# A change to a kernel

A Trainium2 kernel in raw Bass. Each change is traced through the code before it is run; then its result is given, and at the end why.

## The inputs

From the reference program:

~~~python
D_MODEL = 1024
BATCH = 1
SEQ = 2048
DEPTH = 1
DEC_BATCH = 1
DEC_SEQ = 64
PAST_LEN = 512
CHUNK = 64
EPS = 1e-6
GLA_HEADS = 4
GLA_DK = 64
GLA_DV = 128
GLA_KW = GLA_HEADS * GLA_DK
GLA_VW = GLA_HEADS * GLA_DV
GLA_RANK = 16
GLA_TAU = 16.0
POOL_WINDOWS = (2, 4, 8, 16)
POOL_GROUPS = 4
POOL_GW = 128
POOL_W = POOL_GROUPS * POOL_GW
POOL_BUF = 15
GDN_HEADS = 4
GDN_DK = 128
GDN_DV = 128
GDN_KW = GDN_HEADS * GDN_DK
GDN_VW = GDN_HEADS * GDN_DV
CONV_W = 4
GDN_CONV_CH = 2 * GDN_KW + GDN_VW
N_BRANCH = 3
SPLIT_SIZES = (GLA_KW, GLA_KW, GLA_VW, GLA_RANK, GLA_VW,
               POOL_W, POOL_W,
               GDN_CONV_CH, GDN_HEADS, GDN_HEADS, GDN_VW,
               N_BRANCH * D_MODEL)
D_IN = sum(SPLIT_SIZES)
kernel_name = 'hybrid_gla_pool_gdn_stream_step'
_drawn_inputs = setup_inputs
def setup_inputs(seed: int = 0) -> dict:
    key = jax.random.key(seed)
    ks = jax.random.split(key, 24)
    f32 = jnp.float32
    def nrm(k, shape, scale):
        return jax.random.normal(k, shape, f32) * scale
    dt = jnp.exp(jax.random.uniform(ks[21], (DEPTH, GDN_HEADS), f32, math.log(1e-3), math.log(1e-1)))
    return {
        'x_prompt': nrm(ks[0], (BATCH, SEQ, D_MODEL), 1.0),
        'x_sample': nrm(ks[1], (DEC_BATCH, DEC_SEQ, D_MODEL), 1.0),
        'state_gla': nrm(ks[2], (DEPTH, DEC_BATCH, GLA_HEADS, GLA_DK, GLA_DV), 0.3),
        'state_gdn': nrm(ks[3], (DEPTH, DEC_BATCH, GDN_HEADS, GDN_DK, GDN_DV), 0.1),
        'cache_gdn_conv': nrm(ks[4], (DEPTH, DEC_BATCH, CONV_W - 1, GDN_CONV_CH), 1.0),
        'cache_pool': nrm(ks[5], (DEPTH, DEC_BATCH, POOL_BUF, POOL_W), 1.0),
        'norm_pre': 1.0 + nrm(ks[6], (DEPTH, D_MODEL), 0.05),
        'w_in': nrm(ks[7], (DEPTH, D_MODEL, D_IN), D_MODEL ** -0.5),
        'gla_wf2': nrm(ks[8], (DEPTH, GLA_RANK, GLA_KW), GLA_RANK ** -0.5),
        'gla_bf': nrm(ks[9], (DEPTH, GLA_KW), 0.1),
        'gla_norm': 1.0 + nrm(ks[10], (DEPTH, GLA_VW), 0.05),
        'gla_wo': nrm(ks[11], (DEPTH, GLA_VW, D_MODEL), GLA_VW ** -0.5),
        'pool_w': nrm(ks[12], (DEPTH, POOL_GROUPS, POOL_GW, POOL_GW), POOL_GW ** -0.5),
        'pool_scale': 1.0 + nrm(ks[13], (DEPTH, POOL_W), 0.1),
        'pool_wo': nrm(ks[14], (DEPTH, POOL_W, D_MODEL), POOL_W ** -0.5),
        'gdn_conv': nrm(ks[15], (DEPTH, CONV_W, GDN_CONV_CH), CONV_W ** -0.5),
        'gdn_a_log': jnp.log(jax.random.uniform(ks[16], (DEPTH, GDN_HEADS), f32, 1.0, 16.0)),
        'gdn_dt_bias': dt + jnp.log(-jnp.expm1(-dt)),
        'gdn_norm': 1.0 + nrm(ks[17], (DEPTH, GDN_VW), 0.05),
        'gdn_wo': nrm(ks[18], (DEPTH, GDN_VW, D_MODEL), GDN_VW ** -0.5),
        'w_out': nrm(ks[19], (DEPTH, D_MODEL, D_MODEL), D_MODEL ** -0.5),
        'norm_post': 1.0 + nrm(ks[20], (DEPTH, D_MODEL), 0.05),
    }
def setup_inputs(seed=0):
    import zlib
    import numpy as np
    out = dict(_drawn_inputs(seed))
    spreads = {}
    factors = {}
    for name, (base, spread) in spreads.items():
        noise = np.random.default_rng([zlib.crc32(name.encode()), seed]).standard_normal(out[name].shape)
        drawn = base * np.exp(spread * noise) if base else spread * noise
        out[name] = jnp.asarray(drawn.astype(out[name].dtype))
    for name, factor in factors.items():
        out[name] = (out[name] * factor).astype(out[name].dtype)
    return out
~~~

## The kernel

This version passes the check below. Parts that the changes do not touch are left out, as marked.

~~~python
from contextlib import ExitStack
import concourse.bass as bass
from concourse import mybir
F32 = mybir.dt.float32
F32R = mybir.dt.float32r
ALU = mybir.AluOpType
ACT = mybir.ActivationFunctionType
P = 128
DM = 1024
KD = DM // P
NP_ = 2048
NS_ = 64
NT = NP_ + NS_
TILES = 6
TW = NT // TILES
HEADS = 4
CHUNKS = NP_ // P
# ... lines 18 to 21 left out
ROW = NT + 2 * 15
# ... lines 23 to 40 left out
LATE_GATES = CHUNKS
HALF_TOKENS = NT // 2
EARLY_GATES = 24 - LATE_GATES
# ... lines 44 to 59 left out
def at_least(eng, sem, value):
    if isinstance(value, int) and value <= 0:
        return
    eng.wait_ge(sem, value)
# ... lines 64 to 66 left out
    def add(self, semaphore):
        self.semaphores.append(semaphore)
        return semaphore
# ... lines 70 to 78 left out
def halves_packed(x, s):
    return x.rearrange("p h (m t) -> p h m t", t=s)
def column(tensor, n):
# ... lines 82 to 87 stand in the diff
        self.inputs = self.at(0, 2 * self.ROWS * P).rearrange("p (s r t) -> p s r t", s=2, t=P)
# ... lines 89 to 94 stand in the diff
        feat = d["feat"]
        sp.dma_start(self.inputs[:, p, :, 0:n], feat[:, R_GLA_K:R_END, bass.ds(c * P, n)]).then_inc(self.landed[p], 16)
        for half in range(2):
            rows = slice(HALF * half, HALF * half + HALF)
            sp.dma_start(self.q_pad[rows, p, half::2, 0:n],
                         feat[rows, R_GLA_Q:R_GLA_Q + 2, bass.ds(c * P, n)]).then_inc(self.landed[p], 16)
class BlockWeights:
    def __init__(self, nc, context, held):
        def sb(name, shape, dt=F32):
            return context.enter_context(nc.sbuf_tensor(name, shape, dt))
        self.raw = sb("w_raw", [P, 2, DM])
# ... lines 106 to 108 left out
        self.zero_set = held.add(nc.alloc_semaphore("zero_set"))
        self.landed = [held.add(nc.alloc_semaphore(f"w_landed{p}")) for p in range(2)]
        self.high_ready = held.add(nc.alloc_semaphore("w_high"))
        self.split_ready = held.add(nc.alloc_semaphore("w_split"))
# ... lines 113 to 124 left out
MIDDLE = PROJ_TILES // 2
PROJ_W = 416
MIDDLE_PART = HALF_TOKENS - MIDDLE * PROJ_W
# ... lines 128 to 133 left out
class Halves:
# ... lines 135 to 140 left out
    def tile(self, k, t):
        if t == MIDDLE:
            at = self.starts[0] + k * HALF_TOKENS + MIDDLE * PROJ_W
            step = self.starts[1] - self.starts[0] - MIDDLE * PROJ_W
            return bass.AP(self.words[:, :].tensor, at, [[self.row, P], [step, 2], [1, MIDDLE_PART]])
        half, start = (0, t * PROJ_W) if t < MIDDLE else (1, MIDDLE_PART + (t - MIDDLE - 1) * PROJ_W)
# ... lines 147 to 149 left out
def norm_pieces(t):
# ... lines 151 to 154 left out
    if end > middle:
        first = max(start, middle)
# ... lines 157 to 168 left out
def project_phase(nc, d, hi, lo, consts, weights, first):
    with ExitStack() as ctx, Held(nc) as held:
        def sb(name, shape, dt=F32):
            return ctx.enter_context(nc.sbuf_tensor(name, shape, dt))
        def sem(name):
            return held.add(nc.alloc_semaphore(name))
        w_hi, w_lo = weights.hi, weights.lo
        rows = [0, 2 * ROW, 3 * ROW, 3 * ROW + 2 * SIG_W, 3 * ROW + 2 * SIG_W + 4 * P]
        X = first.at(rows[0], rows[1]).rearrange("p (s t) -> p s t", s=2)
        T = first.at(rows[1], rows[2])
# ... lines 179 to 182 left out
        IN = 4
        x_in = [X[:, 1, 0:DM], X[:, 1, DM:2 * DM], T[:, 0:DM], T[:, DM:2 * DM]]
        x_scaled = [Y[:, 0, 0:DM], Y[:, 0, DM:2 * DM]]
        gain = first.at(rows[2], rows[2] + DM)
# ... lines 187 to 203 left out
        gain_landed = sem("gain_landed")
        x_landed = [sem(f"x_landed{b}") for b in range(IN)]
# ... lines 206 to 240 left out
        squares_ready = sem("squares_ready")
        norm_ready = sem("norm_ready")
        qkv_ready = sem("qkv_ready")
# ... lines 244 to 250 stand in the diff
            @block.gpsimd
            def _(pool):
                nc.gpsimd.memset(weights.zero[:, :], 0.0).then_inc(weights.zero_set, 1)
# ... lines 254 to 578 left out
            def _(dve):
# ... lines 580 to 588 left out
                def low(t):
                    dve.wait_ge(hi_ready, t + 1)
                    for half, cols, own in norm_pieces(t):
                        last = nc.vector.tensor_tensor(lo[half][:, :, cols], turned[:, t % 2, :, own],
# ... lines 593 to 620 left out
                for c in range(CHUNKS + 1):
                    at = slice(c * P, c * P + (P if c < CHUNKS else NS_))
# ... lines 623 to 716 left out
                def conv(j, p, stored=None):
# ... lines 718 to 726 left out
                    if stored is not None:
                        dve.wait_ge(qkv_stored[p], stored)
# ... lines 729 to 747 left out
                def conv_norm(j, p):
                    dve.wait_ge(norm_ready, j + 1)
                    nc.vector.tensor_tensor(Y[:, p, 0:NT], Y[:, p, 0:NT], T[:, 0:NT],
                                            ALU.mult).then_inc(qkv_ready, 1)
# ... lines 752 to 774 left out
                nc.vector.memset(first.q_pad[0:HALF, :, 1::2, :], 0.0)
                nc.vector.memset(first.q_pad[HALF:P, :, 0::2, :], 0.0).then_inc(first.pad_set, 1)
            @block.sync
            def _(sp):
                def load_x(t):
# ... lines 780 to 787 stand in the diff
                    weights.load(sp, d, f, f)
                for t in range(IN, norm_tiles):
# ... lines 790 to 810 left out
                def store(dst, row, ready, count, stored):
                    sp.wait_ge(ready, count)
                    sp.dma_start(dst, row).then_inc(stored, 16)
# ... lines 814 to 862 left out
                with sp.Fori(0, EARLY_GATES // 2 - 2) as i:
                    for p in (1, 0):
                        load_next(i * 2 + (F_GATE + 3 - p), p)
                        sp.wait_ge(act_free, i * (2 * PROJ_TILES) + (A_GATE + 2 - p) * PROJ_TILES)
                        sp.dma_start(gates[:, bass.ds(i * 2 + (1 - p), 1)].rearrange("p a n -> p (a n)"),
                                     Y[:, p, 0:NT]).then_inc(gate_stored[p], 16)
                for p in range(2):
                    sp.wait_ge(qkv_stored[p], 6 * 16)
                first.load(sp, d, CHUNKS, 0, NS_)
                first.load(sp, d, 0, 1)
                for n in range(EARLY_GATES - 4, EARLY_GATES - 2):
                    p = 1 - n % 2
                    store(gates[:, n], Y[:, p, 0:NT], act_free, (A_GATE + n + 1) * PROJ_TILES, gate_stored[p])
                    load_next(F_LATE - 2 + n - (EARLY_GATES - 4), 1 - (n - (EARLY_GATES - 4)))
                for n, tiles, p in ((0, (3, 6), 1), (1, (3, 5), 0), (1, (5, 6), 0)):
                    at = slice(tiles[0] * TW, tiles[1] * TW)
                    store(gates[:, EARLY_GATES - 2 + n, at], Y[:, p, at], act_free,
# ... lines 880 to 887 stand in the diff
    with ExitStack() as ctx, Held(nc) as held:
        def sb(name, shape, dt=F32):
            return ctx.enter_context(nc.sbuf_tensor(name, shape, dt))
        def bank(name, shape=(P, HEADS, P)):
            return ctx.enter_context(nc.psum_tensor(name, list(shape), F32))
# ... lines 893 to 896 left out
        inputs, q_pad, in_landed, pad_set = first.inputs, first.q_pad, first.landed, first.pad_set
# ... lines 898 to 906 left out
        X = sb("X", [P, HEADS, HALF])
# ... lines 908 to 928 left out
        state, gla_state = sb("state", [P, HEADS, P]), sb("gla_state", [P, HEADS, P])
# ... lines 930 to 951 left out
        S = {n: held.add(nc.alloc_semaphore(n)) for n in PE_ + DVE_ + ACT_ + POOL_}
        z_ready = held.add(nc.alloc_semaphore("z_ready"))
        z_taken = held.add(nc.alloc_semaphore("z_taken"))
        xt_products = held.add(nc.alloc_semaphore("xt_products"))
        xt_updated = held.add(nc.alloc_semaphore("xt_updated"))
        x_turned = held.add(nc.alloc_semaphore("x_turned"))
        x_taken = held.add(nc.alloc_semaphore("x_taken"))
        pairs_ready = held.add(nc.alloc_semaphore("pairs_ready"))
        pairs_masked = held.add(nc.alloc_semaphore("pairs_masked"))
        att_added = held.add(nc.alloc_semaphore("att_added"))
        h_landed = [held.add(nc.alloc_semaphore(f"h_landed{t}")) for t in range(3)]
        h_good = [held.add(nc.alloc_semaphore(f"h_good{t}")) for t in range(3)]
# ... lines 964 to 966 left out
        gate_ready = held.add(nc.alloc_semaphore("gate_ready"))
        gate_taken = held.add(nc.alloc_semaphore("gate_taken"))
        gate_stored = [held.add(nc.alloc_semaphore(f"late_gate_stored{p}")) for p in range(2)]
        row_landed = [held.add(nc.alloc_semaphore(f"row_landed{p}")) for p in range(2)]
        masks_landed = held.add(nc.alloc_semaphore("masks_landed"))
        eps_ready = held.add(nc.alloc_semaphore("eps_ready"))
        state_landed = held.add(nc.alloc_semaphore("state_landed"))
        state_zero = held.add(nc.alloc_semaphore("state_zero"))
        state_stored, out_stored, outg_stored = late.state_stored, late.out_stored, late.outg_stored
        feat, outs, gates = d["feat"], d["branch_out"], d["gates"]
        def now(eng, name, c):
            eng.wait_ge(S[name], c + (2 if name in EARLY else 1))
        def before(eng, name, c):
            assert name in EARLY, name
            eng.wait_ge(S[name], c + 1)
        def preload(eng, names):
            for name in names:
                if name in EARLY:
                    eng.sem_inc(S[name], 1)
# ... lines 986 to 991 left out
        with nc.Block() as block:
            @block.sync
            def _(sp):
                def load_rows(c, p, n=P):
                    g = feat[AT_G:AT_G + HEADS, R_GB, bass.ds(c * P, n)]
                    sp.dma_start(g_row[:, p, :, 0:n], g.rearrange("(a h) t -> a h t", a=1)
                                 .to_broadcast([P, HEADS, n])).then_inc(row_landed[p], 16)
                def load(c, p, n=P):
                    first.load(sp, d, c, p, n)
                    load_rows(c, p, n)
                def load_h(t):
                    cols = slice(t * TW, (t + 1) * TW)
                    for part, h in enumerate((h_hi, h_lo)):
                        sp.dma_start(h[:, :, cols].bitcast(F32), d["h_second"][:, part, :, cols]) \
# ... lines 1006 to 1011 stand in the diff
                        load_gate_w(c + 1, 0, next_half)
                    for T in range(TILES):
                        r, t = T // 3, T % 3
# ... lines 1015 to 1020 stand in the diff
                                     .rearrange("p a n -> p (a n)"), gate_row[:, T % 2]) \
                            .then_inc(gate_stored[T % 2], 16)
                        if T == 0 and next_half is not None:
                            sp.wait_ge(gate_w_split, c * 2 + F_LATE)
                            load_gate_w(c + 1, 1, next_half)
                def store(c, tok, n=P):
                    now(sp, "outg_ready", c)
                    sp.dma_start(outs[:, 0:4, bass.ds(tok * P, n)], out_sb[1][:, :, 0:n]).then_inc(outg_stored, 16)
                    now(sp, "out_ready", c)
                    sp.dma_start(outs[:, 8:12, bass.ds(tok * P, n)], out_sb[0][:, :, 0:n]).then_inc(out_stored, 16)
                def store_states(c, gdn, gla):
                    now(sp, "dS_taken", c)
                    now(sp, "dSg_taken", c)
# ... lines 1034 to 1039 stand in the diff
                    sp.sem_inc(gate_stored[q], 16)
# ... lines 1041 to 1049 stand in the diff
                def outputs(c, tok, p):
                    store(c, tok)
                    load(tok + 2, p)
                gate_traffic(0, 0, None)
                store_states(0, "new_gdn_sample", "new_gla_sample")
                store(0, CHUNKS, NS_)
                load(1, 0)
                with sp.Fori(0, CHUNKS // 4 - 1) as i:
                    for p in range(2):
                        gate_traffic(i * 2 + (1 + p), 0, 0)
                        outputs(i * 2 + (1 + p), i * 2 + p, 1 - p)
# ... lines 1061 to 1071 stand in the diff
                        outputs(i * 2 + (1 + p), i * 2 + p, 1 - p)
                gate_traffic(CHUNKS - 1, 1, 1)
                store(CHUNKS - 1, CHUNKS - 2)
# ... lines 1075 to 1077 left out
                for q in range(2):
                    sp.wait_ge(gate_stored[q], 16 * ((CHUNKS // 2 + 1) * TILES // 2 + 1))
                late.load_in_chunk_phase(sp, d)
                store_states(CHUNKS, "new_gdn_prompt", "new_gla_prompt")
                store(CHUNKS, CHUNKS - 1)
                for q in range(2):
                    sp.wait_ge(gate_stored[q], 16 * ((CHUNKS + 1) * TILES // 2 + 1))
            SAMPLE, FIRST, SECOND = (0, 0, 0, NS_), (1, 0, 1, P), (2, 1, 0, P)
            LAST = (CHUNKS, CHUNKS // 2, 0, P)
            def per_chunk(eng, chunk):
# ... lines 1088 to 1094 left out
            def _(pe):
# ... lines 1096 to 1101 left out
                def parts(this, then):
                    c, i, p, n = this
                    I = inputs[:, p]
                    L = levels_of(n)
                    sample = n == NS_
                    steps = [0]
                    def gate_products(count):
                        count *= 3
                        for g in range(steps[0], min(steps[0] + count, GATE_STEPS)):
                            T, k, part = g // (3 * KD), g // 3 % KD, g % 3
# ... lines 1112 to 1114 left out
                            if k == 0 and part == 0:
                                pe.wait_ge(gate_taken, c * TILES + (T + 1))
                                pe.wait_ge(h_good[t], c + 1)
                            w = gate_w_lo if part == 2 else gate_w_hi
                            h = h_lo if part == 1 else h_hi
                            mm = matmul(gate_bank[:, T % 2, 0:TW], w[:, slot(r), k], h[:, k, t * TW:(t + 1) * TW],
# ... lines 1121 to 1123 left out
                        steps[0] = min(steps[0] + count, GATE_STEPS)
                    def state_read():
                        now(pe, "QK_taken", c)
                        now(pe, "k_dec_ready", c)
                        before(pe, "dS_taken", c)
# ... lines 1129 to 1135 stand in the diff
                    def pairs(g):
                        b, levels = g // 2, LEVEL_GROUPS[g % 2]
                        if g == 0:
# ... lines 1139 to 1305 left out
            def _(act):
# ... lines 1307 to 1318 left out
                def gates_out(c, t):
                    act.wait_ge(gate_ready, c * TILES + (t + 1))
                    act.wait_ge(gate_stored[t % 2], c * (TILES // 2 * 16) + (t // 2 + 1) * 16)
                    copy(gate_row[:, t % 2], gate_bank[:, t % 2, 0:TW]).then_inc(gate_taken, 1)
# ... lines 1323 to 1344 left out
                def chunk(this, then):
                    c, i, p, n = this
                    L = levels_of(n)
# ... lines 1348 to 1384 left out
                        gates_out(c, 4)
                        gates_out(c, 5)
# ... lines 1387 to 1399 stand in the diff
                tt = nc.gpsimd.tensor_tensor
                def split_gate_w(c, r):
                    weights.split(nc, pool, c + (F_LATE + r) // 2 - 1, c * 2 + (F_LATE - 2 + r), slot(r))
                def queries(c, i, p, n):
# ... lines 1404 to 1406 left out
                    for l in range(levels_of(n)):
                        for b in range(2):
                            f = second_halves(F[:, l + 1, b:b + 1, 0:n], 1 << l)
                            tt(halves_packed(QF[:, l, 2 * b:2 * b + 2, 0:n // 2], 1 << l),
                               second_halves(q[:, 2 * b:2 * b + 2], 1 << l),
                               f.to_broadcast([P, 2] + list(f.shape[2:])), ALU.mult)
# ... lines 1413 to 1417 left out
                def chunk(this, then):
# ... lines 1419 to 1423 left out
                    tt(att[0:n, :, 0:n], dec[0:n, :, 0:n],
                       upper[0:n, 0:n].rearrange("p (a b) -> p a b", a=1).to_broadcast([n, HEADS, n]),
                       ALU.mult).then_inc(S["att_masked"], 1)
                    now(pool, "e_row_ready", c)
                    before(pool, "outg_ready", c)
                    tt(k_dec[:, :, 0:n], I[:, R_GDN_K - R_GLA_K:R_GDN_K - R_GLA_K + 4, 0:n], e_row[:, :, 0:n],
                       ALU.mult).then_inc(S["k_dec_ready"], 1)
                    tt(q_dec[:, :, 0:n], I[:, R_GDN_Q - R_GLA_K:R_GDN_Q - R_GLA_K + 4, 0:n], e_row[:, :, 0:n],
                       ALU.mult).then_inc(S["q_dec_ready"], 1)
                    if gates:
                        pool.wait_ge(gate_ready, c * TILES + 3)
# ... lines 1435 to 1437 left out
                    L = levels_of(n)
# ... lines 1439 to 1449 left out
                    if gates:
                        pool.wait_ge(gate_ready, c * TILES + TILES)
                        split_gate_w(c + 1, 1)
                preload(pool, POOL_)
                pool.sem_inc(att_added, missing(NS_))
# ... lines 1455 to 1460 stand in the diff
                tt, stt, cp = nc.vector.tensor_tensor, nc.vector.scalar_tensor_tensor, nc.vector.tensor_copy
                def gate_sums(c, i, p, n):
# ... lines 1463 to 1465 left out
                    for b in range(2):
                        last = nc.vector.tensor_tensor_scan(F[:, 0, b, 0:n], ones[:, 0:n],
                                                            inputs[:, p, R_LOGF - R_GLA_K + b, 0:n],
                                                            0.0, ALU.mult, ALU.add)
# ... lines 1470 to 1502 left out
                def zero_states():
                    dve.wait_ge(state_stored, 5 * 16)
                    nc.vector.memset(state[:, :, :], 0.0)
                    nc.vector.memset(gla_state[:, :, :], 0.0).then_inc(state_zero, 1)
                def chunk(this, then):
                    c, i, p, n = this
                    I = inputs[:, p]
                    L = levels_of(n)
# ... lines 1511 to 1527 left out
                    tt(k_tok[0:n], ring[0][0:n], per_token(d_col[0:n]), ALU.mult).then_inc(S["kt_taken"], 1)
# ... lines 1529 to 1553 left out
                    def take_pairs(g):
                        b, first, last = g // 2, LEVEL_GROUPS[g % 2].start, min(LEVEL_GROUPS[g % 2].stop, L)
                        dve.wait_ge(pairs_ready, c * HEADS + g + 1)
                        tt(masked[0:n, 2 * b:2 * b + 2, first:last, 0:n // 2].rearrange("p h l t -> p l h t"),
                           pair_bank[0:n, 0:last - first, 0:n].rearrange("p l (h t) -> p l h t", h=2),
                           level_masks[0:n, first:last, 0:n // 2].rearrange("p l (a t) -> p l a t", a=1)
                           .to_broadcast([n, last - first, 2, n // 2]), ALU.mult).then_inc(pairs_masked, 1)
                    ahead = {4: range(0, 4), 5: range(4, LEVELS)}
                    for l in range(1, L):
# ... lines 1563 to 1573 left out
                        if l == 1:
                            now(dve, "diag", c)
                            tt(gla_att[0:n, :, 0:n], ring[0][0:n, :, 0:n], over_heads(ident[0:n, 0:n]),
                               ALU.mult).then_inc(S["diag_taken"], 1)
# ... lines 1578 to 1599 left out
                    tt(U[0:n], U[0:n], per_token(beta), ALU.mult).then_inc(S["U0_ready"], 1)
                    if then is not None:
                        keys(*then)
                    def scale_outputs(name, which, ready):
                        now(dve, ready, c)
                        now(dve, name + "_squared", c)
                        tt(sq[which][0:n], ring[which][0:n], per_token(rstd[0:n, which]),
                           ALU.mult).then_inc(S[name + "_scaled"], 1)
                    def gate_outputs(name, which, z, done):
                        now(dve, name, c)
                        dve.wait_ge(out_stored if which == 0 else outg_stored, c * 16 + 16)
                        tt(out_sb[which][:, :, 0:n], ring[which][:, :, 0:n], I[:, z - R_GLA_K:z - R_GLA_K + 4, 0:n],
                           ALU.mult).then_inc(S[done], 1)
# ... lines 1613 to 1615 left out
                    for h in range(HEADS):
                        last = stt(state[:, h], state[:, h], e_last[:, p, h:h + 1], ring[1][:, h], ALU.mult, ALU.add)
                    last.then_inc(S["dS_taken"], 1)
                    now(dve, "dSg", c)
                    for h in range(HEADS):
                        rows = half_of(h)
                        last = stt(gla_state[rows, h], gla_state[rows, h], f_last[rows, p, h // 2:h // 2 + 1],
                                   ring[2][rows, h], ALU.mult, ALU.add)
                    last.then_inc(S["dSg_taken"], 1)
                    gate_outputs("OT", 0, R_GDN_Z, "out_ready")
                    gate_outputs("OgT", 1, R_GLA_Z, "outg_ready")
                    if then is None:
# ... lines 1628 to 1634 stand in the diff
                dve.wait_ge(state_zero, 1)
                preload(dve, DVE_)
                dve.sem_inc(z_taken, missing(NS_))
                dve.sem_inc(xt_updated, missing(NS_))
                dve.sem_inc(pairs_masked, 1)
                decay_columns(*SAMPLE)
# ... lines 1641 to 1646 stand in the diff
    FIRST = 3
    THEN = 4
    def __init__(self, nc, held, offset):
        def at(name, shape):
# ... lines 1651 to 1657 left out
        self.ring_at, self.wo_ring = at("wo_ring", [P, 2, 12, P])
        self.o_at, self.o_raw = at("o_raw", [P, 12, BT])
        self.gate_at, self.gate = at("gate", [P, 2, 12, BT])
        self.end = offset
        self.w_out_first = nc.alloc_sbuf_tensor_at("w_out_first", [P, self.FIRST, DM], F32, offset=self.ring_at)
        self.w_out_then = nc.alloc_sbuf_tensor_at("w_out_then", [P, self.THEN, DM], F32, offset=self.o_at)
        self.wo_landed = [held.add(nc.alloc_semaphore(f"wo_landed{p}")) for p in range(2)]
        self.o_landed = held.add(nc.alloc_semaphore("o_landed"))
        self.gate_landed = [held.add(nc.alloc_semaphore(f"gate_landed{p}")) for p in range(2)]
        self.first_landed = held.add(nc.alloc_semaphore("w_out_first_landed"))
        self.then_landed = held.add(nc.alloc_semaphore("w_out_then_landed"))
        self.state_stored = held.add(nc.alloc_semaphore("state_stored"))
        self.out_stored = held.add(nc.alloc_semaphore("out_stored"))
        self.outg_stored = held.add(nc.alloc_semaphore("outg_stored"))
# ... lines 1672 to 1674 left out
    def load_o(self, sp, d, t):
        sp.dma_start(self.o_raw[:, :, :], d["branch_out"][:, :, bass.ds(t * BT, BT)]).then_inc(self.o_landed, 16)
    def load_gates(self, sp, d, t, half):
        sp.dma_start(self.gate[:, half], d["gates"][:, half * 12:half * 12 + 12, bass.ds(t * BT, BT)]) \
            .then_inc(self.gate_landed[half], 16)
# ... lines 1680 to 1683 left out
        for half in range(2):
# ... lines 1685 to 1691 left out
class EarlySplit:
# ... lines 1693 to 1695 left out
    def __init__(self, nc, held, weights_at, slot_at):
# ... lines 1697 to 1706 left out
        self.wo_high, self.wo_split = (held.add(nc.alloc_semaphore(n)) for n in ("wo_high", "wo_split"))
        self.o_high, self.o_split = (held.add(nc.alloc_semaphore(n)) for n in ("o_high", "o_split"))
# ... lines 1709 to 1723 left out
def closing_phase(nc, d, late, early):
    K = 12
    LAST = TILES_B - 1
    with ExitStack() as ctx, Held(nc) as held:
        def sem(name):
            return held.add(nc.alloc_semaphore(name))
        def over(name, offset, shape, dt=F32):
            return nc.alloc_sbuf_tensor_at(name, shape, dt, offset=offset)
        BLOCK, PART, ROW = early.BLOCK, early.PART, 4 * DM
# ... lines 1733 to 1740 left out
        at = early.behind_weights
# ... lines 1742 to 1752 left out
        x_in = over("x_again", early.weights_at, [P, 2, DM])
        w_last = over("wout_last", late.gate_at, [P, DM])
        m_raw = over("m_raw", late.gate_at + ROW, [P, 2, KD, P])
        gain = over("post_gain", late.ring_at, [P, DM])
        squares = over("y_squares", late.ring_at + ROW, [P, DM])
        result = over("result", late.o_at, [P, 2, DM])
        normed = over("normed", late.o_at + 2 * ROW, [P, 2, DM])
        y = ctx.enter_context(nc.psum_tensor("y", [P, 2, 3, 512], F32))
        y_tok = ctx.enter_context(nc.psum_tensor("y_tok", [P, DM], F32))
        def tokens_bank(p):
            return y[:, 0, 0:2, :].rearrange("p a b -> p (a b)") if p else y_tok
# ... lines 1764 to 1771 left out
        gain_landed = sem("post_gain_landed")
        m_landed = [sem("m_landed0"), sem("m_landed1")]
        x_landed = [sem("x_again0"), sem("x_again1")]
        m_high, m_split = sem("m_high"), sem("m_split")
# ... lines 1776 to 1782 stand in the diff
            return slice(4 * b, 4 * b + 4)
        def w_raw(k):
            if k < late.FIRST:
# ... lines 1786 to 1789 left out
        with nc.Block() as block:
            @block.sync
            def _(sp):
# ... lines 1793 to 1799 left out
                def tile(t, first=False):
# ... lines 1801 to 1807 left out
                    for m in range(KD):
                        store_merged(t, m)
                        if first and m + 4 < KD:
# ... lines 1811 to 1813 left out
                def load_m(t, p, n=P):
                    sp.dma_start(m_raw[:, p, :, 0:n], d["merged"][:, :, bass.ds(t * P, n)]).then_inc(m_landed[p], 16)
                def load_x(t, p, n=P):
                    x = d["x_prompt"][bass.ds(t * P, P), :] if n == P else d["x_sample"]
                    sp.dma_start(x_in[0:n, p], x).then_inc(x_landed[p], 16)
                def load_next_m(t, p, n=P):
# ... lines 1820 to 1828 stand in the diff
                with sp.Fori(1, LAST) as t:
                    tile(t)
# ... lines 1831 to 1841 left out
                sp.dma_start(gain[:, :], d["norm_post"].to_broadcast([P, DM])).then_inc(gain_landed, 16)
# ... lines 1843 to 1847 left out
                with sp.Fori(0, CHUNKS // 2 - 1) as i:
                    for p in range(2):
                        load_next_m(i * 2 + (p + 2), p)
                        store(i * 2 + p, p)
                        load_x(i * 2 + (p + 2), p)
                load_next_m(CHUNKS, 0, NS_)
# ... lines 1854 to 1861 stand in the diff
                def weights_high(m):
                    act.wait_ge(late.wo_landed[m % 2], (m // 2 + 1) * 16)
# ... lines 1864 to 1866 left out
                def open_gates(t, half):
                    act.wait_ge(late.gate_landed[half], t * 16 + 16)
                    nc.scalar.activation(gate[:, half], gate[:, half], ACT.Sigmoid).then_inc(gates_open, 1)
# ... lines 1870 to 1893 left out
                def statistics(t, p, n):
                    act.wait_ge(tok_ready, t + 1)
                    if not (isinstance(t, int) and t < 2):
                        act.wait_ge(normed_ready, t - 1)
# ... lines 1898 to 1900 left out
                    nc.scalar.activation(stat[0:n, p, 1:2], stat[0:n, p, 0:1], ACT.Ln, bias=eps[0:n, 0:1],
                                         scale=1.0 / DM).then_inc(log_ready, 1)
# ... lines 1903 to 1938 left out
            def _(pe):
# ... lines 1940 to 1957 left out
                def token_tile(t, p, n):
                    pe.wait_ge(m_split, t + 1)
                    if isinstance(t, int) and t == 1:
                        pe.wait_ge(y_gated, TILES_B * KD - 1)
                    elif not (isinstance(t, int) and t < 2):
                        pe.wait_ge(normed_ready, t - 1)
                    for half in range(2):
                        cols = slice(half * 512, half * 512 + 512)
                        out = tokens_bank(p)[0:n, cols]
                        for k in range(KD):
                            if isinstance(t, int) and t == 0 and half == 0:
                                pe.wait_ge(w_split, k + 1)
                            nc.tensor.matmul(out, m_hi[:, p, k, 0:n], w_hi[:, k, cols], start=(k == 0), stop=False)
                            nc.tensor.matmul(out, m_hi[:, p, k, 0:n], w_lo[:, k, cols], start=False, stop=False)
                            mm = nc.tensor.matmul(out, m_lo[:, p, k, 0:n], w_hi[:, k, cols], start=False,
                                                  stop=(k == KD - 1))
                    mm.then_inc(tok_ready, 1)
# ... lines 1975 to 1986 left out
            def _(dve):
# ... lines 1988 to 1995 left out
                def gated(t, m, first=False):
# ... lines 1997 to 2002 left out
                    nc.vector.tensor_tensor(prod[:, m % 2], y[:, m % 2, :, 0:BT], g, ALU.mult).then_inc(y_gated, 1)
# ... lines 2004 to 2018 left out
                def norm(t, p, n):
                    v, vr, vrr, r, better = (stat[0:n, p, i:i + 1] for i in (0, 1, 3, 2, 4))
                    stt = nc.vector.scalar_tensor_tensor
                    dve.wait_ge(rstd_ready, t + 1)
                    nc.vector.tensor_scalar(v, v, 1.0 / DM, EPS, ALU.mult, ALU.add).then_inc(newton, 1)
                    dve.wait_ge(newton, t * 4 + 1)
                    stt(vr, v, -0.5, r, ALU.mult, ALU.mult).then_inc(newton, 1)
                    dve.wait_ge(newton, t * 4 + 2)
                    nc.vector.tensor_tensor(vrr, vr, r, ALU.mult).then_inc(newton, 1)
                    dve.wait_ge(newton, t * 4 + 3)
                    stt(better, vrr, 1.5, r, ALU.add, ALU.mult).then_inc(newton, 1)
# ... lines 2030 to 2035 stand in the diff
                low(0, 2)
                weights_low(1)
                for m in range(KD - 1):
# ... lines 2039 to 2044 left out
                    gated(0, m, first=True)
# ... lines 2046 to 2059 left out
                dve.wait_ge(gain_landed, 16)
# ... lines 2061 to 2073 left out
            def _(pool):
# ... lines 2075 to 2085 left out
                def token_tile(t, i, p, n):
                    pool.wait_ge(x_landed[p], i * 16 + 16)
                    if not (isinstance(t, int) and t < 2):
                        pool.wait_ge(stored[p], i * 16)
                    pool.wait_ge(normed_ready, t + 1)
                    nc.gpsimd.tensor_tensor(result[0:n, p], normed[0:n, p], x_in[0:n, p],
                                            ALU.add).then_inc(result_ready, 1)
                tile(0, first=True)
                with pool.Fori(1, TILES_B) as t:
                    tile(t)
                token_tile(0, 0, 0, P)
                token_tile(1, 0, 1, P)
# ... lines 2098 to 2104 stand in the diff
        late = LateWeights(nc, held, h_offset)
        with ExitStack() as ctx:
            def halves(context, names):
# ... lines 2108 to 2117 left out
            first = ChunkInputs(nc, ctx, held)
# ... lines 2119 to 2221 left out
~~~

## The check

Each version is built for the chip and then run in the instruction-level simulator with its race detector on. The run must end, and the outputs must be finite and agree with the reference within bounds. A version can fail by a data race, a semaphore race, a deadlock, NaN or inf, wrong values, a read of memory that it has not written, or a refusal by the build. The simulator fills memory that was never written with NaN and refuses most reads of bytes that still belong to an earlier tile.

## Change 1, to the kernel above

~~~diff
--- before.py
+++ after.py
@@ -82,6 +82,7 @@
     return tensor[:, n:n + 1] if isinstance(n, int) else tensor[:, bass.ds(n, 1)]
 class ChunkInputs:
     ROWS = R_END - R_GLA_K
+    STORES = (EARLY_GATES // 2 + 1, EARLY_GATES // 2)
     def __init__(self, nc, context, held):
         words = 2 * self.ROWS * P + 2 * HEADS * P
         self.bytes = context.enter_context(nc.sbuf_tensor("rows_then_inputs", [P, words], F32))
@@ -89,6 +90,10 @@
         self.q_pad = self.at(2 * self.ROWS * P, words).rearrange("p (s h t) -> p s h t", s=2, t=P)
         self.landed = [held.add(nc.alloc_semaphore(f"in_landed{p}")) for p in range(2)]
         self.pad_set = held.add(nc.alloc_semaphore("pad_set"))
+        self.gate_stored = [held.add(nc.alloc_semaphore(f"gate_stored{p}")) for p in range(2)]
+    def rows_stored(self, eng):
+        for p, count in enumerate(self.STORES):
+            eng.wait_ge(self.gate_stored[p], count * 16)
     def at(self, a, b):
         return self.bytes[:, a:b]
     def load(self, sp, d, c, p, n=P):
@@ -244,7 +249,7 @@
         qkv_stored = [sem("qkv_stored0"), sem("qkv_stored1")]
         caches_stored = sem("caches_stored")
         h_saved = sem("h_saved")
-        gate_stored = [sem("gate_stored0"), sem("gate_stored1")]
+        gate_stored = first.gate_stored
         feat, gates, outs = d["feat"], d["gates"], d["branch_out"]
         PARAMS = 12 * 16
         with nc.Block() as block:
@@ -780,8 +785,8 @@
                     x = d["x_prompt"][t * P:(t + 1) * P, :] if t < CHUNKS else d["x_sample"]
                     sp.dma_start(x_in[t % IN][0:norm_width(t)], x).then_inc(x_landed[t % IN], 16)
                 load_x(0)
+                sp.dma_start(gain[:, :], d["norm_pre"].to_broadcast([P, DM])).then_inc(gain_landed, 16)
                 sp.dma_start(consts[:, :], d["consts"]).then_inc(consts_landed, 16)
-                sp.dma_start(gain[:, :], d["norm_pre"].to_broadcast([P, DM])).then_inc(gain_landed, 16)
                 for t in range(1, IN):
                     load_x(t)
                 for f in range(2):
@@ -880,8 +885,6 @@
                           (A_GATE + EARLY_GATES - 2) * PROJ_TILES + n * 3 + tiles[1] - 3, gate_stored[p])
                 sp.wait_ge(caches_stored, 4 * 16)
                 sp.wait_ge(h_saved, 2 * 16)
-                sp.wait_ge(gate_stored[1], EARLY_GATES // 2 * 16)
-                sp.wait_ge(gate_stored[0], (EARLY_GATES // 2 + 1) * 16)
 def chunk_phase(nc, d, consts, h_hi, h_lo, late, early_split, weights, first):
     TURNS = LEVELS - 2
     LEVEL_GROUPS = (range(0, 4), range(4, LEVELS))
@@ -1006,6 +1009,9 @@
                             .then_inc(h_landed[t], 16)
                 def load_gate_w(c, r, half):
                     weights.load(sp, d, c * 2 + (F_LATE - 2 + r - half * LATE_GATES), slot(r))
+                def good(t):
+                    sp.wait_ge(h_landed[t], 2 * 16)
+                    sp.sem_inc(h_good[t], CHUNKS // 2)
                 def gate_traffic(c, half, next_half, swap=False):
                     if next_half is not None:
                         sp.wait_ge(gate_w_split, c * 2 + (F_LATE - 1))
@@ -1015,6 +1021,8 @@
                         if swap and r == 1:
                             sp.wait_ge(gate_ready, c * TILES + (T + 1))
                             load_h(t)
+                        if swap and T == TILES - 1:
+                            good(0)
                         sp.wait_ge(gate_taken, c * TILES + (T + 3))
                         sp.dma_start(gates[:, bass.ds(c * 2 + (EARLY_GATES - 2 + r - half * LATE_GATES), 1),
                                            half * HALF_TOKENS + t * TW:half * HALF_TOKENS + (t + 1) * TW]
@@ -1034,6 +1042,8 @@
                     sp.dma_start(d[gdn].rearrange("h d v -> d h v"), state[:, :, :]).then_inc(state_stored, 16)
                     for h in range(HEADS):
                         sp.dma_start(d[gla][h], gla_state[half_of(h), h]).then_inc(state_stored, 16)
+                for t in range(3):
+                    sp.sem_inc(h_good[t], CHUNKS // 2 + 1)
                 sp.sem_inc(out_stored, 16)
                 sp.sem_inc(outg_stored, 16)
                 for q in range(2):
@@ -1041,9 +1051,8 @@
                 load_rows(CHUNKS, 0, NS_)
                 load_rows(0, 1)
                 sp.dma_start(masks[:, :], d["masks"]).then_inc(masks_landed, 16)
-                for t in range(3):
-                    sp.sem_inc(h_good[t], CHUNKS // 2 + 1)
-                sp.wait_ge(state_zero, 1)
+                first.rows_stored(sp)
+                sp.wait_ge(state_zero, 2)
                 sp.dma_start(state[:, :, :], d["state_gdn"].rearrange("h d v -> d h v")).then_inc(state_landed, 16)
                 for h in range(HEADS):
                     sp.dma_start(gla_state[half_of(h), h], d["state_gla"][h]).then_inc(state_landed, 16)
@@ -1061,11 +1070,10 @@
                 gate_traffic(CHUNKS // 2 - 1, 0, 0)
                 outputs(CHUNKS // 2 - 1, CHUNKS // 2 - 2, 1)
                 gate_traffic(CHUNKS // 2, 0, 1, swap=True)
-                for t in range(3):
+                for t in range(1, 3):
                     if t == 2:
                         outputs(CHUNKS // 2, CHUNKS // 2 - 1, 0)
-                    sp.wait_ge(h_landed[t], 2 * 16)
-                    sp.sem_inc(h_good[t], CHUNKS // 2)
+                    good(t)
                 with sp.Fori(CHUNKS // 4, CHUNKS // 2 - 1) as i:
                     for p in range(2):
                         gate_traffic(i * 2 + (1 + p), 1, 1)
@@ -1129,7 +1137,7 @@
                         if sample:
                             pe.wait_ge(state_landed, 5 * 16)
                         elif isinstance(c, int) and c == 1:
-                            pe.wait_ge(state_zero, 2)
+                            pe.wait_ge(state_zero, 3)
                         for h in range(HEADS):
                             mm = matmul(ring[2][0:n, h], k_dec[:, h, 0:n], state[:, h], start=True, stop=True)
                         mm.then_inc(S["R"], 1)
@@ -1387,13 +1395,14 @@
                     else:
                         before(act, "outg_ready", c)
                         early_split.high(act, nc, late)
+                act.sem_inc(gate_taken, 2)
                 use_log_exp_tables(nc)
                 act.wait_ge(eps_ready, 1)
                 preload(act, ACT_)
                 act.sem_inc(x_taken, missing(NS_))
-                act.sem_inc(gate_taken, 2)
                 for step in (decay_rows, decay_diffs, decay_matrix, forget_gates):
                     step(*SAMPLE)
+                first.rows_stored(act)
                 per_chunk(act, chunk)
             @block.gpsimd
             def _(pool):
@@ -1455,6 +1464,7 @@
                 pool.wait_ge(pad_set, 1)
                 pool.wait_ge(masks_landed, 16)
                 queries(*SAMPLE)
+                first.rows_stored(pool)
                 per_chunk(pool, chunk)
             @block.vector
             def _(dve):
@@ -1628,7 +1638,6 @@
                         early_split.low(dve, nc, late)
                 nc.vector.memset(eps[:, :], EPS).then_inc(eps_ready, 1)
                 nc.vector.memset(F[:, LEVELS, :, 0:NS_], 0.0)
-                nc.vector.memset(gla_state[:, :, :], 0.0)
                 nc.vector.memset(X0[:, :, :], 0.0)
                 nc.vector.memset(Z[:, :, :, :], 0.0)
                 nc.vector.memset(M[0:HALF, :, 0:HALF], 0.0).then_inc(state_zero, 1)
@@ -1641,6 +1650,8 @@
                 gate_sums(*SAMPLE)
                 gate_diffs(*SAMPLE, range(LEVELS))
                 dve.wait_ge(masks_landed, 16)
+                first.rows_stored(dve)
+                nc.vector.memset(gla_state[:, :, :], 0.0).then_inc(state_zero, 1)
                 per_chunk(dve, chunk)
 class LateWeights:
     BYTES = 4
@@ -1776,7 +1787,7 @@
         tok_ready = sem("y_tok_ready")
         sum_ready, log_ready, rstd_ready = sem("sum_ready"), sem("log_ready"), sem("post_rstd_ready")
         newton = sem("newton")
-        normed_ready, result_ready = sem("normed_ready"), sem("result_ready")
+        normed_ready, result_ready, last_ready = sem("normed_ready"), sem("result_ready"), sem("last_ready")
         stored = [sem("stored0"), sem("stored1")]
         eps_set = sem("post_eps_set")
         def rows(b):
@@ -1820,9 +1831,8 @@
                     sp.wait_ge(m_split, t - 1)
                     load_m(t, p, n)
                 def store(t, p, n=P):
-                    y_out = d["y_prompt"][bass.ds(t * P, P), :] if n == P else d["y_sample"]
                     sp.wait_ge(result_ready, t + 1)
-                    sp.dma_start(y_out, result[0:n, p]).then_inc(stored[p], 16)
+                    sp.dma_start(d["y_prompt"][bass.ds(t * P, P), :], result[0:n, p]).then_inc(stored[p], 16)
                 tile(0, first=True)
                 sp.wait_ge(wo_split, KD)
                 late.load_first(sp, d)
@@ -1854,8 +1864,11 @@
                 store(CHUNKS - 2, 0)
                 load_x(CHUNKS, 0, NS_)
                 store(CHUNKS - 1, 1)
-                store(CHUNKS, 0, NS_)
-                sp.wait_ge(stored[0], 16 * (CHUNKS // 2 + 1))
+                for half in range(2):
+                    at = slice(half * 512, half * 512 + 512)
+                    sp.wait_ge(last_ready, 1 + half)
+                    sp.dma_start(d["y_sample"][:, at], result[0:NS_, 0, at]).then_inc(stored[0], 16)
+                sp.wait_ge(stored[0], 16 * (CHUNKS // 2 + 2))
                 sp.wait_ge(stored[1], 16 * (CHUNKS // 2))
             @block.scalar
             def _(act):
@@ -2030,6 +2043,17 @@
                     dve.wait_ge(newton, t * 4 + 4)
                     if not (isinstance(t, int) and t < 2):
                         dve.wait_ge(result_ready, t - 1)
+                    if n < P:
+                        dve.wait_ge(x_landed[p], (CHUNKS // 2 + 1) * 16)
+                        dve.wait_ge(stored[p], CHUNKS // 2 * 16)
+                        for half in range(2):
+                            at = slice(half * 512, half * 512 + 512)
+                            nc.vector.scalar_tensor_tensor(normed[0:n, p, at], tokens_bank(p)[0:n, at], better,
+                                                           gain[0:n, at], ALU.mult, ALU.mult).then_inc(normed_ready, 1)
+                            dve.wait_ge(normed_ready, t + 1 + half)
+                            nc.vector.tensor_tensor(result[0:n, p, at], normed[0:n, p, at], x_in[0:n, p, at],
+                                                    ALU.add).then_inc(last_ready, 1)
+                        return
                     nc.vector.scalar_tensor_tensor(normed[0:n, p], tokens_bank(p)[0:n], better, gain[0:n],
                                                    ALU.mult, ALU.mult).then_inc(normed_ready, 1)
                 nc.vector.memset(eps[:, :], EPS).then_inc(eps_set, 1)
@@ -2098,7 +2122,6 @@
                 with pool.Fori(1, CHUNKS // 2) as i:
                     token_tile(i * 2, i, 0, P)
                     token_tile(i * 2 + 1, i, 1, P)
-                token_tile(CHUNKS, CHUNKS // 2, 0, NS_)
 def program(nc, d):
     with Held(nc) as held:
         h_offset = (nc.sbuf_base + 31) // 32 * 32
~~~

### Trace

1. Hunks in diff order.
- `ChunkInputs` gains `STORES`, `gate_stored` (two semaphores under the outer `held`) and `rows_stored(eng)`. `project_phase` aliases `first.gate_stored`.
- The `gain` load moves ahead of the `consts` load on the SP queue.
- The two closing `gate_stored` waits of `project_phase` are removed.
- `good(t)` is factored out. `good(0)` moves into `gate_traffic` at `swap and T == TILES - 1`. The first `h_good` increments move earlier on SP.
- SP waits `rows_stored`, then `state_zero` at 2 instead of 1. PE waits 3 instead of 2 for chunk 1.
- ACT's `sem_inc(gate_taken, 2)` moves up. ACT, Pool and DVE call `rows_stored` before `per_chunk`. The `gla_state` memset moves behind DVE's call and increments `state_zero`.
- Closing phase: `last_ready` is new. The sample tile's add moves from Pool to DVE in two halves of 512 columns, is stored by two DMAs, and `stored[0]` ends at `CHUNKS // 2 + 2`.

2. Counts in `STORES`. CHUNKS = 2048/128 = 16, so EARLY_GATES = 24 - 16 = 8 and STORES = (5, 4). Slot 1 stores gates 0, 2, 4 and the part (3,6) of gate 6: 4 DMAs. Slot 0 stores gates 1, 3, 5 and the parts (3,5) and (5,6) of gate 7: 5 DMAs. The totals 80 and 64 are final values, so a wait for them covers every store. They equal the removed waits.

3. Does the semaphore survive the phase exit with stores in flight? `held.add` in `ChunkInputs.__init__` uses the `held` of `program` (`first = ChunkInputs(nc, ctx, held)`), not the phase's own `Held`. The late pair is named `late_gate_stored`, so the names differ. No increment lands on a semaphore that the first phase's `Held` gives back.

4. Which bytes are still being read when the chunk phase begins? The last stores read `Y[:, 1, 1056:2112]` and `Y[:, 0, 1056:2112]` (TW = 352). X and T of the project phase lie in `first.bytes`, and the input loads into it predate the change. New chunk-phase tensors may reuse Y's bytes. Writes that precede `rows_stored`:
- SP: `load_rows` into `g_row`, and `masks`.
- ACT: the four SAMPLE steps.
- Pool: `queries(*SAMPLE)` into QF and `q_state`.
- DVE: eps, F, X0, Z, M, then the decay columns, gate sums and differences.

The declarations of Y and of all these tensors are left out, so their offsets cannot be formed. What is printed: `state` is loaded after SP's call, `gla_state` is cleared after DVE's call, and all per-chunk writes of ACT, Pool and DVE follow their own calls. PE has no SBUF write port by the Trainium skill's SBUF page, so its lack of a call costs nothing. The placement of the other early writes stays unproved.

5. Deadlock through `rows_stored`? The stores were issued by SP in the previous block, after their `act_free` waits. No later instruction feeds them, so 80 and 64 arrive unaided.

6. `state_zero`. DVE increments at the M memset (1), at the `gla_state` memset (2), and in `zero_states` (3). SP waits 2 before loading the states. DVE reaches its second increment after `masks_landed` 16, which SP issues before that wait. So there is no cycle. `zero_states` waits for `state_stored` 5*16, stored by SP later in chunk 0, so 3 cannot stand in for 2. PE at chunk 1 waits 3, after both zero memsets. Chunk 0 waits `state_landed` 80, and those DMAs follow `state_zero` 2, so the rows of `gla_state` that no DMA fills are zero. DVE's own printed `wait_ge(state_zero, 1)` still follows the M memset.

7. Could the full `gla_state` memset wipe a landed state? The loads wait for its completion increment, 2. Closed.

8. `gate_taken` early. PE's first gate product waits `gate_taken` 1 and `h_good` 1. Both increments now come sooner: h_good starts at 16//2+1 = 9. Is `h_hi` complete by then? `h_good` was a bare SP increment before too. `gate_bank` is PSUM, and the removed waits guarded DMA reads of Y, which cannot touch PSUM by the PSUM page. Copies into `gate_row` are in `chunk`, behind ACT's `rows_stored`. SP's first gate store wants `gate_taken` 3, and the seed gives only 2, so it needs one real copy. Closed.

9. `good(0)`. In chunk 8 with swap, T = 3 waits `gate_ready` 8*6+4 = 52 and issues `load_h(0)`; T = 4 and 5 issue `load_h(1)` and `load_h(2)`. Then `good(0)` waits `h_landed[0]` 32, all of both DMAs, and raises `h_good[0]` from 9 to 17. Chunk 9 waits 10, which 9 does not satisfy; chunk 16 waits 17. Tile 0 can begin earlier but only on landed data. Does PE need something SP has yet to do? Its gate T = 5 needs h_good[2] >= 9, already present. Tiles 1 and 2 keep their order in the loop, with `outputs` before 2. Closed.

10. The `gain` and `consts` swap. Each has its own semaphore and destination, so order on the queue carries nothing.

11. Sample tile, t = 16, p = 0, n = 64. `x_landed[0]` receives loads for t = 0, 2, ..., 16: 9 loads, 144, and the wait is (8+1)*16 = 144. `load_x(16)` follows `store(14, 0)`, whose wait `result_ready` 15 proves that Pool has read x_in slot 0. `stored[0]` 128 is the stores of t = 0..14, all 8 of them, so `result` slot 0 is free and Pool's write of t = 14 is ordered through it.

12. `normed`. DVE waits `result_ready` 15, so Pool's read of slot 0 for t = 14 is done. `normed_ready` stands at 16 after t = 15. Half 0 makes 17 and DVE waits 16+1+0 = 17. Half 1 makes 18 and DVE waits 18. This wait is what the Vector page demands for a same-engine read after write. `better` is covered by `newton` 16*4+4. Pool's last wait is 16, met only after t = 15's write. ACT and PE wait for t - 1 = 15 at most.

13. Operand legality. The first op reads one PSUM tensor, one bank of `y_tok` per half, plus SBUF gain and the pointer scalar. The second reads two SBUF tensors, both starting at partition 0, so no quadrant mismatch. The slices [64, 512] match on both sides. PE has no later tile, and ACT's statistics on this bank precede `rstd_ready`.

14. The stores. SP waits `last_ready` 1, then 2, each a completion increment of the add it stores. `stored[0]` ends at 8+2 = 10 increments, 160, equal to 16*(8+2). The new DMAs follow `last_ready`, so they cannot help DVE's wait for 128. `result_ready` ends at 16, and `store(CHUNKS, 0, NS_)`, which wanted 17, is gone with Pool's last tile. The generic `store` now sees only n = P. Closed.

15. Weighing. No counter, operand or cycle fails in the printed lines. The riskiest new access is a chunk-phase write over Y while the last gate stores read it. For `gla_state` it is closed by `first.rows_stored(dve)`, and for `state` by `first.rows_stored(sp)`. For the early writes of step 4 the offsets are not shown, which leaves a data race as the main remaining risk. A pass is the forecast.

Verdict before the run: it passes the check (chance of passing: 77 in 100).

### Result

The version passed the check.

## Why change 1 passed

A near version failed with a semaphore race:

~~~text
SemaphoreRace: DVE (I-12332) increments semaphore 148:result_ready from 16 to 17 and is not ordered after SP (I-10735)'s wait for it >= 16, which can be met by Pool (I-12477) (incremented it to 16) and also by this update: on hardware the wait may pass after either.
~~~

From that version to this one:

~~~diff
--- before.py
+++ after.py
@@ -1788,5 +1788,5 @@
         sum_ready, log_ready, rstd_ready = sem("sum_ready"), sem("log_ready"), sem("post_rstd_ready")
         newton = sem("newton")
-        normed_ready, result_ready = sem("normed_ready"), sem("result_ready")
+        normed_ready, result_ready, last_ready = sem("normed_ready"), sem("result_ready"), sem("last_ready")
         stored = [sem("stored0"), sem("stored1")]
         eps_set = sem("post_eps_set")
@@ -1867,5 +1867,5 @@
                 for half in range(2):
                     at = slice(half * 512, half * 512 + 512)
-                    sp.wait_ge(result_ready, CHUNKS + 1 + half)
+                    sp.wait_ge(last_ready, 1 + half)
                     sp.dma_start(d["y_sample"][:, at], result[0:NS_, 0, at]).then_inc(stored[0], 16)
                 sp.wait_ge(stored[0], 16 * (CHUNKS // 2 + 2))
@@ -2053,5 +2053,5 @@
                             dve.wait_ge(normed_ready, t + 1 + half)
                             nc.vector.tensor_tensor(result[0:n, p, at], normed[0:n, p, at], x_in[0:n, p, at],
-                                                    ALU.add).then_inc(result_ready, 1)
+                                                    ALU.add).then_inc(last_ready, 1)
                         return
                     nc.vector.scalar_tensor_tensor(normed[0:n, p], tokens_bank(p)[0:n], better, gain[0:n],
~~~

The likeliest place to break is the sample tile's new add on DVE, because Pool still counts the other tiles on `result_ready`. `store(CHUNKS - 1, 1)` waits for `result_ready` at 16, meant to be Pool's add for t = 15. Before its sample adds DVE waits only for `result_ready` at `t - 1` = 15, so nothing orders DVE after Pool's sixteenth increment.

In the near version DVE's adds also incremented `result_ready`. The message names the three parties: SP's wait for >= 16, Pool's increment to 16, and DVE's increment from 16 to 17. Had DVE been first, its increment would have made 16, and SP could have stored `result` slot 1 before Pool wrote it.

`.then_inc(last_ready, 1)` keeps this right. `result_ready` again has one incrementing engine and ends at 16. `last_ready` is incremented only by DVE, and SP waits for 1 and then 2. The deciding rule, that a wait which one engine's increment can meet must not be one that another engine's unordered update can meet instead, comes from the message. The checker printed nothing further against the early chunk-phase writes; their offsets are left out.

On a chip. No chip run of this version is shown, and a pass in the simulator leaves that open.

The trace in hindsight. The forecast was right. Step 14 decided it: it matched `last_ready` 1 and 2 to DVE's two adds and found that `result_ready` ends at 16. It did not say why a second semaphore is needed, namely that DVE has waited only for 15 while SP waits for 16, so the real risk was closed by counts alone. Step 4 rested on left-out declarations of Y and the chunk-phase tensors; the pass settles its open doubt for the simulator only.

To carry over. When one tile's work moves to another engine, check whether its completion increments may share a semaphore with the old engine: if the new engine's increment is ordered neither after the old one's last increment nor after the wait for that count, the wait can be met by the wrong one.
